# A change to a kernel

A Trainium2 kernel in raw Bass. Each change is traced through the code before it is run; then its result is given, and at the end why.

## The inputs

From the reference program:

~~~python
D_MODEL = 2048
BATCH = 1
SEQ = 256
DEPTH = 1
CHUNK = 64
EPS = 1e-6
POOL_WIDTH = 1024
POOL_WINDOWS = (2, 4, 8, 16)
N_POOL_GROUPS = 4
POOL_GROUP = POOL_WIDTH // N_POOL_GROUPS
N_Q_HEADS = 16
N_KV_HEADS = 4
HEAD_DIM = 64
ATTN_WIDTH = N_Q_HEADS * HEAD_DIM
KV_WIDTH = N_KV_HEADS * HEAD_DIM
WINDOW = 128
WINDOW_CHUNKS = WINDOW // CHUNK
CONV_WIDTH = 1024
CONV_KERNEL = 31
N_BRANCHES = 3
IN_SPLITS = (POOL_WIDTH, POOL_WIDTH, ATTN_WIDTH, KV_WIDTH, KV_WIDTH, ATTN_WIDTH,
             CONV_WIDTH, CONV_WIDTH, CONV_WIDTH, N_BRANCHES * D_MODEL)
IN_WIDTH = 2 * POOL_WIDTH + 2 * ATTN_WIDTH + 2 * KV_WIDTH + 3 * CONV_WIDTH + N_BRANCHES * D_MODEL
kernel_name = "hybrid_pool_swa_conformer_parallel"
_drawn_inputs = setup_inputs
def setup_inputs(seed: int = 0) -> dict:
    key = jax.random.key(seed)
    ks = jax.random.split(key, 20)
    f32 = jnp.float32
    def nrm(k, shape, scale):
        return jax.random.normal(k, shape, f32) * scale
    L, D = DEPTH, D_MODEL
    return {
        "x": nrm(ks[0], (BATCH, SEQ, D), 1.0),
        "c": nrm(ks[1], (BATCH, D), 1.0),
        "norm_g": 1.0 + nrm(ks[2], (L, D), 0.05),
        "w_ada": nrm(ks[3], (L, D, 3 * D), 0.5 * D ** -0.5),
        "b_ada": nrm(ks[4], (L, 3 * D), 0.01),
        "w_in": nrm(ks[5], (L, D, IN_WIDTH), D ** -0.5),
        "pool_w": nrm(ks[6], (L, N_POOL_GROUPS, POOL_GROUP, POOL_GROUP), POOL_GROUP ** -0.5),
        "pool_scale": 1.0 + nrm(ks[7], (L, POOL_WIDTH), 0.1),
        "attn_sink": nrm(ks[8], (L, N_Q_HEADS), 1.0),
        "conv_dw": nrm(ks[9], (L, CONV_KERNEL, CONV_WIDTH), CONV_KERNEL ** -0.5),
        "conv_dw_b": nrm(ks[10], (L, CONV_WIDTH), 0.01),
        "conv_ln_g": 1.0 + nrm(ks[11], (L, CONV_WIDTH), 0.05),
        "conv_ln_b": nrm(ks[12], (L, CONV_WIDTH), 0.01),
        "conv_pw": nrm(ks[13], (L, CONV_WIDTH, CONV_WIDTH), CONV_WIDTH ** -0.5),
        "w_branch_pool": nrm(ks[14], (L, POOL_WIDTH, D), POOL_WIDTH ** -0.5),
        "w_branch_attn": nrm(ks[15], (L, ATTN_WIDTH, D), ATTN_WIDTH ** -0.5),
        "w_branch_conv": nrm(ks[16], (L, CONV_WIDTH, D), CONV_WIDTH ** -0.5),
        "w_out": nrm(ks[17], (L, D, D), D ** -0.5),
        "final_g": 1.0 + nrm(ks[18], (D,), 0.05),
    }
def setup_inputs(seed=0):
    import zlib
    import numpy as np
    out = dict(_drawn_inputs(seed))
    spreads = {}
    factors = {'norm_g': 6.072,
     'b_ada': 8.0,
     'pool_scale': 5.814,
     'attn_sink': 8.0,
     'conv_dw_b': 64.0,
     'conv_ln_g': 49.522,
     'conv_ln_b': 200.0}
    for name, (base, spread) in spreads.items():
        noise = np.random.default_rng([zlib.crc32(name.encode()), seed]).standard_normal(out[name].shape)
        drawn = base * np.exp(spread * noise) if base else spread * noise
        out[name] = __import__('jax').numpy.asarray(drawn.astype(out[name].dtype))
    for name, factor in factors.items():
        out[name] = (out[name] * factor).astype(out[name].dtype)
    return out
~~~

## The kernel

This version passes the check below. Parts that the changes do not touch are left out, as marked.

~~~python
import concourse.bass as bass
from concourse import mybir
from contextlib import ExitStack
P = 128
D_MODEL, SEQ = 2048, 256
TH = SEQ // P
KT = D_MODEL // P
COLS = 512
PK = 4
RING = 4
EPS = 1e-6
BRANCH = 1024
BT = BRANCH // P
TAPS = 31
HEADS, KV_HEADS, HEAD_DIM = 16, 4, 64
GROUP = HEADS // KV_HEADS
CHUNK = 64
WINDOWS = (2, 4, 8, 16)
PAD = 16
SLOT = TAPS - 1 + SEQ
COL_POOL_U, COL_POOL_Z, COL_Q, COL_KV, COL_ATTN_Z = 0, 1024, 2048, 3072, 3584
COL_CONV_A, COL_CONV_B, COL_CONV_Z, COL_GATES = 4608, 5632, 6656, 7680
MASKED = -1e30
V_NORM_G, V_B_ADA, V_POOL_SCALE, V_DW_B, V_LN_G, V_LN_B, V_ROWS = 0, 16, 64, 72, 80, 88, 96
CHUNKS = [("a0", 4), ("b0", 4), ("a1", 4), ("b1", 4), ("u0", 4), ("u1", 4), ("zp0", 4), ("zp1", 4),
# ... lines 26 to 30 left out
OPEN = ("a0", "b0", "a1", "b1", "u0", "u1", "zp0")
QUARTERS = 4
WIDTH = len(OPEN)
OPENING = WIDTH * QUARTERS
STAY = 2
NUM, CHUNK_OF, END = {}, {}, {}
# ... lines 37 to 46 left out
M_END = _m
LOADS = [(_kind, 0, _i) for _kind in ("scale", "shift") for _i in range(4)]
for _k in range(QUARTERS):
    for _j in range(WIDTH):
        LOADS += [("weights", WIDTH * _k + _j, 0)]
        if _k + 1 < QUARTERS and 2 <= _j < 6:
            LOADS += [("shift", _k + 1, _j - 2), ("scale", _k + 1, _j - 2)]
GATE_AFTER = (112, 113, 115, 116, 118, 119, 121, 122, 124, 125, 127, 128, 130, 131, 133, 134)
for _m in range(OPENING, M_END):
    LOADS += [("weights", _m, 0)]
    if _m in GATE_AFTER:
        LOADS += [("gate", *divmod(GATE_AFTER.index(_m), 4))]
LOAD_OF = {load: g for g, load in enumerate(LOADS)}
RAWS = 6
SLOT_OF, BEFORE = [], []
_last = {_s: -1 for _s in range(RAWS)}
for _g in range(len(LOADS)):
    _s = _g % RAWS if _g <= LOAD_OF["weights", WIDTH * (QUARTERS - 1), 0] else min(range(RING), key=_last.get)
    SLOT_OF.append(_s)
    BEFORE.append(_last[_s])
    _last[_s] = _g
def load_of(m):
    return LOAD_OF["weights", m, 0]
def landed(g):
    return 16 * sum(s == SLOT_OF[g] for s in SLOT_OF[:g + 1])
def shifts(g):
    return sum(load[0] == "shift" for load in LOADS[:g + 1])
def raws(g):
    return g + 1 - shifts(g)
TAPS_AT = {m: 4 for m in range(26, 88)}
QUAD = 32
def program(nc, a, out):
    F32 = mybir.dt.float32
    F32R = mybir.dt.float32r
    ALU = mybir.AluOpType
    ACT = mybir.ActivationFunctionType
    AX = mybir.AxisListType.X
    SHARE = 1280
    base = 16512
    KB = 1024
    def at(name, shape, dt, offset):
        return nc.alloc_sbuf_tensor_at(name, shape, dt, offset=base + offset)
    act_h = at("act_h", [P, KT, SEQ], F32R, 0)
    act_l = at("act_l", [P, KT, SEQ], F32R, 16 * KB)
    wh = at("wh", [P, RING, PK, COLS], F32R, 32 * KB)
    wl = at("wl", [P, RING, PK, COLS], F32R, 64 * KB)
    raw = [at(f"raw{s}", [P, PK, COLS], F32, offset * KB) for s, offset in enumerate((96, 104, 112, 120, 128, 184))]
    square_out = at("square_out", [P, D_MODEL], F32, 144 * KB)
    h_tmp = at("h_tmp", [P, PK, SEQ], F32, 136 * KB)
    x_chan = at("x_chan", [P, KT, SEQ], F32, 144 * KB)
    x_tok = at("x_tok", [P, TH, D_MODEL], F32, 160 * KB)
    ada_sums = at("ada_sums", [P, COLS], F32, 176 * KB)
    shift_rows = at("shift_rows", [P, COLS], F32, 178 * KB)
    c_wide = at("c_wide", [P, KT, QUAD], F32, 180 * KB)
    part = {name: at(f"part_{name}", [P, TH, COLS], F32, offset * KB)
            for name, offset in (("a1", 192), ("b1", 196), ("u0", 160), ("u1", 164), ("zp0", 140))}
# ... lines 103 to 137 left out
    ones = at("ones", [P, P], F32, 200 * KB + 512)
# ... lines 139 to 141 left out
    gate_sums = at("gate_sums", [P, COLS], F32, 201 * KB + 2944)
# ... lines 143 to 146 left out
    c_act = small[:, 0:16]
# ... lines 148 to 152 left out
    mod_shift = small[:, 56:60]
# ... lines 154 to 164 left out
    with ctx:
        def bank(name, shape):
            return ctx.enter_context(nc.psum_tensor(name, shape, F32))
        def sem(name):
            return ctx.enter_context(nc.semaphore(name))
        acc = [bank("acc_even", [P, TH, COLS]), bank("acc_odd", [P, TH, COLS])]
        pa = bank("side_a", [P, 2 * COLS])
        pb = bank("side_b", [P, 2 * COLS])
        pa_tok = pa[:, :].rearrange("p (h c) -> p h c", h=TH)
        pb_tok = pb[:, :].rearrange("p (h c) -> p h c", h=TH)
        x_loaded = [sem("x_low_loaded"), sem("x_high_loaded")]
        vec_loaded, tap_loaded = sem("vec_loaded"), sem("tap_loaded")
        c_loaded, sink_loaded, pool_w_loaded = sem("c_loaded"), sem("sink_loaded"), sem("pool_w_loaded")
        gate_b_loaded, x_res_loaded, final_loaded = sem("gate_b_loaded"), sem("x_res_loaded"), sem("final_loaded")
        stored = sem("stored")
        loaded = [sem(f"loaded_{s}") for s in range(RAWS)]
        high_done = sem("high_done")
        raw_done = sem("raw_done")
        shift_done = sem("shift_done")
        used = sem("used")
        acc_free = [sem("acc_even_free"), sem("acc_odd_free")]
        pool_chain, dve_chain = sem("pool_chain"), sem("dve_chain")
        ident_ready, consts_ready, pads_ready = sem("ident_ready"), sem("consts_ready"), sem("pads_ready")
        counts_ready = sem("counts_ready")
        vec_t, vec_ready, c_ready = sem("vec_transposed"), sem("vec_ready"), sem("c_ready")
        c_spread = sem("c_spread")
        first_loaded, first_high, first_low = sem("first_half_loaded"), sem("first_half_high"), sem("first_half_low")
        part_copied, part_added, part_done = sem("part_copied"), sem("part_added"), sem("part_done")
        part_silu = sem("part_silu")
        var_ready, root_ready = sem("var_ready"), sem("root_ready")
        x_squared, x_scaled = sem("x_squared"), sem("x_scaled")
        x_t, x_copied = sem("x_transposed"), sem("x_copied")
        shift_copied = sem("shift_copied")
        mod_t, mod_ready = sem("mod_transposed"), sem("mod_ready")
        h_full, h_high, h_ready = sem("h_full"), sem("h_high"), sem("h_ready")
        glu_ready, glu_t, glu_copied = sem("glu_ready"), sem("glu_transposed"), sem("glu_copied")
        conv_dve, ln_partial = sem("conv_dve"), sem("ln_partial")
# ... lines 202 to 227 left out
        SOURCE = {"a0": (w_in, COL_CONV_A), "a1": (w_in, COL_CONV_A + COLS), "b0": (w_in, COL_CONV_B),
# ... lines 229 to 241 left out
        def freed(name):
            return acc_free[NUM[name] % 2], NUM[name] // 2 + 1
        def sums_of(name):
            return acc[NUM[name] % 2] if name in NUM else pa_tok
        PARTS = WIDTH - STAY
        part_banks = [pa[:, 0:COLS], pa[:, COLS:2 * COLS], pb[:, COLS:2 * COLS]]
        def part_turn(m, h):
            return 2 * (PARTS * (m // WIDTH) + m % WIDTH - STAY) + h
        def scale_columns(q):
            return pb[:, 1:1 + PK] if q else pb[:, COLS:COLS + PK]
        def x_side(b):
            return acc[b % 2][:, :, :].rearrange("p h (t s) -> p (h t) s", s=SEQ)
        UNITS = 2 * KV_HEADS
        PAIRS = GROUP // 2
        def unit_pair(u):
            return u // 4
        def unit_heads(u):
            for n in range(GROUP):
                j = n // PAIRS
                yield n, j, 2 * unit_pair(u) + j, PAIRS * (u // 2 % 2) + n % PAIRS
        def score_step(u):
            return 71 + 2 * u
        @block.sync
        def _(sp):
            sp.dma_start(c_in, a["c"][0].rearrange("(p k) -> p k", k=KT)).then_inc(c_loaded, 16)
            for g, (kind, q, i) in enumerate(LOADS):
                if g == 1:
                    for h in range(TH):
                        sp.dma_start(x_tok[:, h, :], x_rows[:, h, :]).then_inc(x_loaded[h], 16)
                before = BEFORE[g]
                if before >= 0 and LOADS[before][0] == "shift":
                    sp.wait_ge(shift_done, shifts(before))
                elif before >= 0:
                    sp.wait_ge(raw_done, raws(before))
                if kind == "weights":
                    name, piece, _ = CHUNK_OF[q]
                    w, col = SOURCE[name]
                    k0 = PK * piece
                else:
                    w, k0 = w_ada, PK * i
                    col = COLS * q + {"shift": 0, "scale": D_MODEL, "gate": 2 * D_MODEL}[kind]
                first = 0
                if g == load_of(0):
                    first = PK // 2
                    sp.dma_start(raw[SLOT_OF[g]][:, 0:first, :], w[:, k0:k0 + first, col:col + COLS]
                                 ).then_inc(first_loaded, 16)
                sp.dma_start(raw[SLOT_OF[g]][:, first:PK, :], w[:, k0 + first:k0 + PK, col:col + COLS]
                             ).then_inc(loaded[SLOT_OF[g]], 16)
            for h in range(TH):
                sp.wait_ge(out_ready, h + 1)
                sp.dma_start(out_rows[:, h, 0:SHARE], x_res[:, h, 0:SHARE]).then_inc(stored, 16)
            sp.wait_ge(stored, 16 * 2 * TH)
        @block.gpsimd
        def _(pool):
            count = [0]
            def chained(ins):
                count[0] += 1
                ins.then_inc(pool_chain, 1)
                pool.wait_ge(pool_chain, count[0])
            chained(nc.gpsimd.memset(ident[:, :], 0.0))
            nc.gpsimd.affine_select(out=ident[:, :], in_=ident[:, :], compare_op=ALU.not_equal, fill=1.0,
                                    base=0, pattern=[[-1, P]], channel_multiplier=1).then_inc(ident_ready, 1)
            for row, name, rows in ((V_NORM_G, "norm_g", 16), (V_B_ADA, "b_ada", 48),
                                    (V_POOL_SCALE, "pool_scale", 8), (V_DW_B, "conv_dw_b", 8),
                                    (V_LN_G, "conv_ln_g", 8), (V_LN_B, "conv_ln_b", 8)):
                pool.dma_start(vec_rows[row:row + rows, :], a[name][0].rearrange("(r p) -> r p", p=P)
                               ).then_inc(vec_loaded, 16)
            tap_view = a["conv_dw"][0].rearrange("k (t c) -> (k t) c", c=P)
            for i in range(2):
                pool.dma_start(tap_rows[0:124, i, :], tap_view[124 * i:124 * (i + 1), :]).then_inc(tap_loaded, 16)
            pool.dma_start(sinks, a["attn_sink"][0, :].partition_broadcast(P)).then_inc(sink_loaded, 16)
            nc.gpsimd.iota(inv_count[:, 3, :], pattern=[[1, PAD]], base=1, channel_multiplier=0,
                           allow_small_or_imprecise_dtypes=True).then_inc(counts_ready, 1)
            nc.gpsimd.memset(ones[:, :], 1.0)
            chained(nc.gpsimd.memset(mask[:, :], 0.0))
            nc.gpsimd.memset(mask[0:CHUNK, CHUNK:P], MASKED)
            nc.gpsimd.memset(mask[0:CHUNK, P + 3 * CHUNK:P + 4 * CHUNK], MASKED)
            nc.gpsimd.memset(mask[CHUNK:P, P:P + CHUNK], MASKED).then_inc(consts_ready, 1)
            pool.wait_ge(h_ready, KT)
            pool.dma_start(pool_w[:, :, :, :], a["pool_w"][0].rearrange("g (k p) n -> p g k n", p=P)
                           ).then_inc(pool_w_loaded, 16)
            nc.gpsimd.memset(conv_slots[:, 2:BT + 2, 0:TAPS - 1], 0.0)
            nc.gpsimd.memset(pool_in[:, :, 0:PAD], 0.0).then_inc(pads_ready, 1)
            pool.wait_ge(used, END["pw1"])
            pool.dma_start(x_res[:, :, :], x_rows).then_inc(x_res_loaded, 16)
            pool.dma_start(final_rows[:, :], a["final_g"].partition_broadcast(P)).then_inc(final_loaded, 16)
            pool.wait_ge(y_t, 6)
            pool.dma_start(gate_rows[:, :], a["b_ada"][0, 2 * D_MODEL:3 * D_MODEL].partition_broadcast(P)
                           ).then_inc(gate_b_loaded, 16)
        @block.scalar
        def _(act):
            def split(m):
                if m < M_END:
                    g = load_of(m)
                    act.wait_ge(loaded[SLOT_OF[g]], landed(g))
                    if m >= RING:
                        act.wait_ge(used, m - RING + 1)
                    nc.scalar.activation(wh[:, m % RING], raw[SLOT_OF[g]][:, :, :], ACT.Copy).then_inc(high_done, 1)
            def evacuate(name, dst, func):
                act.wait_ge(used, END[name])
                nc.scalar.activation(dst, sums_of(name)[:, :, :], func).then_inc(acc_free[NUM[name] % 2], 1)
            def spread(dst, src, ready, count, signal):
                act.wait_ge(ready, count)
                nc.scalar.activation(dst, src, ACT.Copy).then_inc(signal, 1)
            def by_tiles(bank_):
                return bank_[:, :].rearrange("p (t s) -> p t s", t=4)
            act.wait_ge(c_loaded, 16)
            nc.scalar.activation(c_act, c_in, ACT.Silu).then_inc(c_ready, 1)
            for h in range(TH):
                act.wait_ge(x_loaded[h], 16)
                if h:
                    act.wait_ge(x_squared, h)
                nc.scalar.activation(square_out[:, :], x_tok[:, h, :], ACT.Square,
                                     accum_out=x_sum[:, h:h + 1]).then_inc(x_squared, 1)
            act.wait_ge(var_ready, 1)
            nc.scalar.activation(x_rstd, x_var, ACT.Sqrt).then_inc(root_ready, 1)
            for b in range(4):
                spread(x_chan[:, 4 * b:4 * b + 4, :], x_side(b), x_t, b + 1, x_copied)
            def copy_shift(q):
                spread(shift_rows[:, :], pb[:, 0:COLS], shift_done, 4 * (q + 1), shift_copied)
            def first_split(half):
                g = load_of(0)
                tiles = slice(PK // 2 * half, PK // 2 * (half + 1))
                if half:
                    act.wait_ge(loaded[SLOT_OF[g]], landed(g))
                else:
                    act.wait_ge(first_loaded, 16)
                nc.scalar.activation(wh[:, 0, tiles, :], raw[SLOT_OF[g]][:, tiles, :], ACT.Copy
                                     ).then_inc(high_done if half else first_high, 1)
            def modulate_tile(t):
                act.wait_ge(mod_ready, 1)
                nc.scalar.activation(act_h[:, t, :], x_chan[:, t, :], ACT.Identity, scale=mod_scale[:, t:t + 1],
                                     bias=mod_shift[:, t:t + 1]).then_inc(h_high, 1)
            def modulate(q):
                act.wait_ge(mod_ready, q + 1)
                act.wait_ge(h_ready, PK * q)
                for t in range(PK):
                    last = nc.scalar.activation(h_tmp[:, t, :], x_chan[:, PK * q + t, :], ACT.Identity,
                                                scale=mod_scale[:, t:t + 1], bias=mod_shift[:, t:t + 1])
                last.then_inc(h_full, 1)
                act.wait_ge(h_full, q)
                nc.scalar.activation(act_h[:, PK * q:PK * q + PK, :], h_tmp[:, :, :], ACT.Copy).then_inc(h_high, PK)
            def keep(m):
                act.wait_ge(used, m + 1)
                for h in range(TH):
                    nc.scalar.activation(part[CHUNK_OF[m][0]][:, h, :], part_banks[part_turn(m, h) % 3], ACT.Copy
                                         ).then_inc(part_copied, 1)
# ... lines 389 to 415 left out
            def softmax_exp(u):
                width = P * (u % 2 + 1)
                act.wait_ge(max_ready, u + 1)
                for g in range(GROUP):
                    cols = slice(g * width, (g + 1) * width)
                    nc.scalar.activation(probs[:, cols], probs[:, cols], ACT.Exp, bias=neg_max[:, g:g + 1],
                                         accum_out=denom[:, g:g + 1])
                nc.scalar.activation(sink_exp, sink_exp, ACT.Exp).then_inc(exp_done, 1)
            def copy_probs(u):
                width = COLS * (u % 2 + 1)
                act.wait_ge(probs_td, u + 1)
                nc.scalar.activation(probs_t[:, :, :].rearrange("p k c -> p (k c)")[:, 0:width],
                                     pb[:, 0:width], ACT.Copy).then_inc(probs_copied, 1)
            def take_q(i):
                name = f"q{i}"
                act.wait_ge(used, END[name])
                for h in range(TH):
                    last = nc.scalar.activation(
                        q_tok[:, h, :].rearrange("p (g k d) -> p k g d", k=2, g=GROUP),
                        sums_of(name)[:, h, :].rearrange("p (k g d) -> p k g d", k=2, g=GROUP), ACT.Copy)
                last.then_inc(acc_free[NUM[name] % 2], 1)
            def gate_sigmoid(name, buffer, merges):
                if merges:
                    act.wait_ge(merged_ready, merges)
                evacuate(name, gate_sig[buffer][:, :, :], ACT.Sigmoid)
            def square_result(j, h, ready):
                act.wait_ge(res_ready, ready)
                if j or h:
                    act.wait_ge(res_squared, TH * j + h)
                nc.scalar.activation(square_dump, x_res[:, h, bass.ts(j, COLS)], ACT.Square,
                                     accum_out=out_sums[:, 4 * h + j:4 * h + j + 1]).then_inc(res_squared, 1)
            for m in range(OPENING - WIDTH - RING + 1, M_END):
# ... lines 448 to 465 left out
                if m in (35, 37):
                    b = (m - 35) // 2
                    act.wait_ge(y_t, 1 + b)
                    for t in range(4):
                        k = 4 * b + t
                        last = nc.scalar.activation(y_h[:, k, :], (pb, pa)[b][:, bass.ts(t, SEQ)], ACT.Copy,
                                                    scale=vec[:, V_POOL_SCALE + k:V_POOL_SCALE + k + 1])
                    last.then_inc(y_high, 1)
                if m == 59:
                    evacuate("za0", zs_attn[:, :, 0:COLS], ACT.Silu)
# ... lines 476 to 518 left out
                if m == 99:
                    act.wait_ge(ln_scaled, 1)
                    for t in range(BT):
                        last = nc.scalar.activation(conv_slots[:, t, 0:SEQ], conv_slots[:, t, 0:SEQ], ACT.Silu,
                                                    scale=vec[:, V_LN_G + t:V_LN_G + t + 1],
                                                    bias=vec[:, V_LN_B + t:V_LN_B + t + 1])
                    last.then_inc(ln_silu, 1)
                if m == 100:
                    act.wait_ge(ln_silu, 1)
# ... lines 528 to 550 left out
        def _(dve):
            count = [0]
            def chained(ins):
                count[0] += 1
                ins.then_inc(dve_chain, 1)
                dve.wait_ge(dve_chain, count[0])
            def split(m):
                if m < M_END:
                    dve.wait_ge(high_done, m + 1)
                    nc.vector.tensor_tensor(wl[:, m % RING], raw[SLOT_OF[load_of(m)]][:, :, :],
                                            wh[:, m % RING].bitcast(F32), ALU.subtract).then_inc(raw_done, 1)
            def low_halves(number, dst_h, dst_l, src):
                dve.wait_ge(y_high, number)
                nc.vector.tensor_tensor(dst_l, src[:, :].rearrange("p (t s) -> p t s", t=4),
                                        dst_h.bitcast(F32), ALU.subtract).then_inc(y_ready, 1)
            def inverse_root(root, var, tmp, number):
                dve.wait_ge(root_ready, number)
                chained(nc.vector.reciprocal(root, root))
                chained(nc.vector.scalar_tensor_tensor(tmp, root, -0.5, root, ALU.mult, ALU.mult))
                chained(nc.vector.tensor_tensor(tmp, tmp, var, ALU.mult))
                chained(nc.vector.scalar_tensor_tensor(root, tmp, 1.5, root, ALU.add, ALU.mult))
            def vectors():
                dve.wait_ge(vec_t, 1)
                nc.vector.tensor_copy(vec[:, :], pa[:, 0:V_ROWS])
                nc.vector.tensor_copy(taps[:, :].rearrange("p (i r) -> p i r", i=2),
                                      pa[:, 128:640].rearrange("p (i r) -> p i r", i=2)[:, :, 0:124]
                                      ).then_inc(vec_ready, 1)
                dve.wait_ge(vec_ready, 1)
                scale_b = vec[:, V_B_ADA + KT:V_B_ADA + 2 * KT]
                chained(nc.vector.tensor_scalar(scale_b, scale_b, 1.0, None, ALU.add))
            def scale_piece(q, i):
                g = LOAD_OF["scale", q, i]
                if q and i == 0:
                    dve.wait_ge(mod_t, q)
                dve.wait_ge(loaded[SLOT_OF[g]], landed(g))
                if i:
                    dve.wait_ge(raw_done, raws(LOAD_OF["scale", q, i - 1]))
                for t in range(PK):
                    src, column = raw[SLOT_OF[g]][:, t, :], c_act[:, PK * i + t:PK * i + t + 1]
                    if i == 0 and t == 0:
                        last = nc.vector.tensor_scalar(ada_sums[:, :], src, column, None, ALU.mult)
                    else:
                        last = nc.vector.scalar_tensor_tensor(ada_sums[:, :], src, column, ada_sums[:, :],
                                                              ALU.mult, ALU.add)
                    if t < PK - 1:
                        chained(last)
                last.then_inc(raw_done, 1)
            def first_split_rest():
                tiles = slice(PK // 2, PK)
                dve.wait_ge(high_done, 1)
                nc.vector.tensor_tensor(wl[:, 0, tiles, :], raw[SLOT_OF[load_of(0)]][:, tiles, :],
                                        wh[:, 0, tiles, :].bitcast(F32), ALU.subtract).then_inc(raw_done, 1)
            def first_split_tile(t):
                dve.wait_ge(first_high, 1)
                nc.vector.tensor_tensor(wl[:, 0, t, :], raw[SLOT_OF[load_of(0)]][:, t, :], wh[:, 0, t, :].bitcast(F32),
                                        ALU.subtract).then_inc(first_low, 1)
            def modulation_columns(q):
                k = PK * q
                dve.wait_ge(mod_t, q + 1)
                if q:
                    dve.wait_ge(h_high, PK * q)
                chained(nc.vector.tensor_tensor(mod_scale, scale_columns(q), vec[:, V_B_ADA + KT + k:V_B_ADA + KT + k + 4],
                                                ALU.add))
                nc.vector.tensor_tensor(mod_scale, mod_scale, vec[:, V_NORM_G + k:V_NORM_G + k + 4], ALU.mult)
                groups = pb[:, 0:COLS].rearrange("p (t g r) -> p t g r", t=PK, g=PK)[:, :, :, 0]
                chained(nc.vector.tensor_reduce(mod_shift, groups, AX, ALU.add))
                nc.vector.tensor_tensor(mod_shift, mod_shift, vec[:, V_B_ADA + k:V_B_ADA + k + 4], ALU.add
                                        ).then_inc(mod_ready, 1)
            def hidden_tile(t):
                dve.wait_ge(mod_ready, 1)
                chained(nc.vector.tensor_scalar(h_tmp[:, t, :], x_chan[:, t, :], mod_scale[:, t:t + 1],
                                                mod_shift[:, t:t + 1], ALU.mult, ALU.add))
                dve.wait_ge(h_high, t + 1)
                nc.vector.tensor_tensor(act_l[:, t, :], h_tmp[:, t, :], act_h[:, t, :].bitcast(F32), ALU.subtract
                                        ).then_inc(h_ready, 1)
            def hidden_low(q):
                dve.wait_ge(h_high, PK * (q + 1))
                nc.vector.tensor_tensor(act_l[:, PK * q:PK * q + PK, :], h_tmp[:, :, :],
                                        act_h[:, PK * q:PK * q + PK, :].bitcast(F32), ALU.subtract).then_inc(h_ready, PK)
            def add_part(m):
                total = part[CHUNK_OF[m][0]]
                dve.wait_ge(used, m + 1)
                dve.wait_ge(part_copied, 2 * PARTS)
                for h in range(TH):
                    nc.vector.tensor_tensor(total[:, h, :], part_banks[part_turn(m, h) % 3], total[:, h, :], ALU.add
                                            ).then_inc(part_added, 1)
            def last_part(name):
                total = part[name][:, :, :]
                dve.wait_ge(used, END[name])
                dve.wait_ge(part_added, 4 * PARTS)
                ins = nc.vector.tensor_tensor(total, sums_of(name)[:, :, :], total, ALU.add)
                if name in NUM:
                    ins.then_inc(acc_free[NUM[name] % 2], 1)
                    dve.wait_ge(*freed(name))
                    nc.vector.engine_nop().then_inc(part_done, 1)
                else:
                    ins.then_inc(part_done, 1)
            dve.wait_ge(c_ready, 1)
            nc.vector.tensor_copy(c_wide[:, :, :], c_act.unsqueeze(2).broadcast_to([P, KT, QUAD])).then_inc(c_spread, 1)
            scale_piece(0, 0)
            dve.wait_ge(x_squared, 2)
            nc.vector.tensor_scalar(x_var, x_sum, 1.0 / D_MODEL, EPS, ALU.mult, ALU.add).then_inc(var_ready, 1)
            dve.wait_ge(var_ready, 1)
            inverse_root(x_rstd, x_var, newton, 1)
            for h in range(TH):
                last = nc.vector.tensor_scalar(x_tok[:, h, :], x_tok[:, h, :], x_rstd[:, h:h + 1], None, ALU.mult)
            last.then_inc(x_scaled, 1)
            scale_piece(0, 1)
            scale_piece(0, 2)
# ... lines 660 to 716 left out
            def pool_windows(i):
                dve.wait_ge(u_copied, i + 1)
                for g in (2 * i, 2 * i + 1):
# ... lines 720 to 735 left out
                    if g == 2 * i:
                        chained(last)
                last.then_inc(mixed_ready, 1)
            def pool_gated(i):
                half = zs_pool[:, :, bass.ts(i, COLS)]
                dve.wait_ge(pool_mm, i + 1)
                if i:
                    dve.wait_ge(*freed("zp1"))
                else:
                    dve.wait_ge(part_silu, 2)
                nc.vector.tensor_tensor(half, (pb_tok, pa_tok)[i], pool_silu[i][:, :, :], ALU.mult
                                        ).then_inc(pool_z_used, 1)
            def score_max(u):
# ... lines 749 to 759 left out
                else:
                    dve.wait_ge(sink_loaded, 16)
                    dve.wait_ge(consts_ready, 1)
                nc.vector.scalar_tensor_tensor(masked, scores, HEAD_DIM ** -0.5,
                                               shown.unsqueeze(1).broadcast_to([P, GROUP, width]),
                                               ALU.mult, ALU.add).then_inc(scores_read, 1)
                dve.wait_ge(scores_read, u + 1)
                chained(nc.vector.tensor_reduce(row_max, masked, AX, ALU.max))
# ... lines 768 to 770 left out
            def denominators(u):
                dve.wait_ge(exp_done, u + 1)
                chained(nc.vector.tensor_tensor(denom, denom, sink_exp, ALU.add))
                nc.vector.reciprocal(inv_den, denom).then_inc(denom_ready, 1)
            def attend(u):
                h = u % 2
                dve.wait_ge(pv_done, u + 1)
                dve.wait_ge(denom_ready, u + 1)
                dve.wait_ge(*freed(f"za{unit_pair(u)}"))
                for n, _, hkv, g in unit_heads(u):
                    z = zs_attn[:, h, bass.ts(hkv * GROUP + g, HEAD_DIM)]
                    last = nc.vector.scalar_tensor_tensor(z, pb[:, bass.ts(n, HEAD_DIM)], inv_den[:, n:n + 1], z,
                                                          ALU.mult, ALU.mult)
                last.then_inc(attn_ready, 1)
            def merge(branch, j):
                name = "b" + branch + str(j)
# ... lines 787 to 795 left out
                else:
                    nc.vector.tensor_tensor(gates, sums_of(name)[:, :, :], gates, ALU.mult
                                            ).then_inc(acc_free[NUM[name] % 2], 1)
                    dve.wait_ge(*freed(name))
                    nc.vector.tensor_tensor(total, total, gates, ALU.add).then_inc(merged_ready, 1)
            def gate_piece(q, i):
                g = LOAD_OF["gate", q, i]
                dve.wait_ge(loaded[SLOT_OF[g]], landed(g))
                if q and i == 0:
                    dve.wait_ge(gate_rows_mm, q)
                for t in range(PK):
# ... lines 807 to 809 left out
                    else:
                        if t:
                            dve.wait_ge(gate_summed, 12 * q + 3 * i + t)
                        else:
                            dve.wait_ge(raw_done, raws(LOAD_OF["gate", q, i - 1]))
                        last = nc.vector.scalar_tensor_tensor(gate_sums[:, :], src, column, gate_sums[:, :],
                                                              ALU.mult, ALU.add)
                    last.then_inc(gate_summed if t < PK - 1 else raw_done, 1)
            def residual(j):
                name, cols = f"o{j}", bass.ts(j, COLS)
                dve.wait_ge(used, END[name])
                if j:
                    dve.wait_ge(res_ready, j)
                nc.vector.tensor_tensor(out_tmp[:, :, :], sums_of(name)[:, :, :],
                                        gate_rows[:, cols].unsqueeze(1).broadcast_to([P, TH, COLS]), ALU.mult
                                        ).then_inc(acc_free[NUM[name] % 2], 1)
                dve.wait_ge(*freed(name))
                nc.vector.tensor_tensor(x_res[:, :, cols], x_res[:, :, cols], out_tmp[:, :, :], ALU.add
                                        ).then_inc(res_ready, 1)
            def scale_result(j):
                cols = bass.ts(j, COLS)
                if j == 0:
                    dve.wait_ge(final_loaded, 16)
                dve.wait_ge(res_squared, TH * (j + 1))
                nc.vector.tensor_tensor(x_res[:, :, cols], x_res[:, :, cols],
                                        final_rows[:, cols].unsqueeze(1).broadcast_to([P, TH, COLS]), ALU.mult)
            taps_done = 0
            for m in range(OPENING - WIDTH - RING + 1, M_END):
# ... lines 838 to 853 left out
                if m in (36, 38):
                    b = (m - 36) // 2
                    dve.wait_ge(y_high, 1 + b)
                    for t in range(4):
                        k = 4 * b + t
                        last = nc.vector.scalar_tensor_tensor(y_l[:, k, :], (pb, pa)[b][:, bass.ts(t, SEQ)],
                                                              vec[:, V_POOL_SCALE + k:V_POOL_SCALE + k + 1],
                                                              y_h[:, k, :].bitcast(F32), ALU.mult, ALU.subtract)
                    last.then_inc(y_ready, 1)
                if m in (88, 91):
                    b = (m - 88) // 3
# ... lines 865 to 882 left out
                if m == 98:
                    dve.wait_ge(ln_sq_summed, 1)
                    nc.vector.tensor_scalar(ln_stat[:, :], pa[:, COLS:COLS + SEQ], 1.0 / BRANCH, EPS,
                                            ALU.mult, ALU.add).then_inc(var_ready, 1)
                    dve.wait_ge(var_ready, 2)
                    inverse_root(ln_rstd[:, :], ln_stat[:, :], ln_newton[:, :], 2)
# ... lines 889 to 905 left out
                if m in (116, 122, 128, 134):
# ... lines 907 to 909 left out
                    row = gate_rows[:, bass.ts(q, COLS)]
                    nc.vector.tensor_tensor(row, row, pa[:, 0:COLS], ALU.add).then_inc(gate_added, 1)
                if m in (131, 133, 135, 137):
                    j = (m - 131) // 2
# ... lines 914 to 938 left out
            for h in range(TH):
                rest = x_res[:, h, cols]
                dve.wait_ge(tile_summed, h + 1)
                chained(nc.vector.tensor_tensor(out_tmp[:, h, :], sums_of("o3")[:, h, :], gate_rows[:, cols],
                                                ALU.mult))
                nc.vector.tensor_tensor(rest, rest, out_tmp[:, h, :], ALU.add).then_inc(res_ready, 1)
                dve.wait_ge(res_squared, 3 * TH + h + 1)
                total = out_sum[:, h:h + 1]
                chained(nc.vector.tensor_reduce(total, out_sums[:, 4 * h:4 * h + 4], AX, ALU.add))
                nc.vector.tensor_scalar(total, total, 1.0 / D_MODEL, EPS, ALU.mult, ALU.add).then_inc(var_ready, 1)
                chained(nc.vector.tensor_tensor(rest, rest, final_rows[:, cols], ALU.mult))
                dve.wait_ge(var_ready, 3 + h)
# ... lines 951 to 955 left out
        def _(pe):
            def products(lhs_h, lhs_l, k, slot, i, sums, h, begin, end):
                tokens = slice(P * h, P * (h + 1))
                xh, xl = lhs_h[:, k, tokens], lhs_l[:, k, tokens]
                nc.tensor.matmul(sums, xh, wh[:, slot, i, :], start=begin, stop=False)
                nc.tensor.matmul(sums, xh, wl[:, slot, i, :], start=False, stop=False)
                return nc.tensor.matmul(sums, xl, wh[:, slot, i, :], start=False, stop=end)
            def piece(lhs_h, lhs_l, k0, m, sums, first, last):
                pe.wait_ge(raw_done, raws(load_of(m)))
                for i in range(PK):
                    for h in range(TH):
                        ins = products(lhs_h, lhs_l, k0 + i, m % RING, i, sums[:, h, :], h,
                                       first and i == 0, last and i == PK - 1)
                ins.then_inc(used, 1)
            def first_piece(sums):
                for i in range(PK):
                    pe.wait_ge(h_ready, i + 1)
                    if i < PK // 2:
                        pe.wait_ge(first_low, i + 1)
                    if i == PK // 2:
                        pe.wait_ge(raw_done, raws(load_of(0)))
                    for h in range(TH):
                        ins = products(act_h, act_l, i, 0, i, sums[:, h, :], h, i == 0, False)
                ins.then_inc(used, 1)
            def transpose4(dst, src, ready):
                for t in range(4):
                    for h in range(TH):
                        ins = nc.tensor.transpose(dst[:, SEQ * t + P * h:SEQ * t + P * (h + 1)],
                                                  src(h, t), ident[:, :])
                ins.then_inc(ready, 1)
            def block_of(buf, col=0):
                return lambda h, t: buf[:, h, col + P * t:col + P * (t + 1)]
            def shift_piece(q, i):
                g = LOAD_OF["shift", q, i]
                pe.wait_ge(loaded[SLOT_OF[g]], landed(g))
                if q and i == 0:
                    pe.wait_ge(mod_ready, q)
                for t in range(PK):
                    rows = slice(QUAD * t, QUAD * (t + 1))
                    ins = nc.tensor.matmul(pb[rows, 0:COLS], c_wide[:, PK * i + t, :], raw[SLOT_OF[g]][:, t, :],
                                           start=(i == 0), stop=(i == 3), tile_position=(0, QUAD * t))
                ins.then_inc(shift_done, 1)
            def scale_sums(q):
                pe.wait_ge(raw_done, raws(LOAD_OF["scale", q, 3]))
                pe.wait_ge(consts_ready, 1)
                for t in range(PK):
                    ins = nc.tensor.matmul(scale_columns(q)[:, t:t + 1], ada_sums[:, P * t:P * (t + 1)], ones[:, 0:1],
                                           start=True, stop=True)
                return ins
            def modulation(q):
                pe.wait_ge(shift_copied, q + 1)
                for t in range(PK):
                    ins = nc.tensor.transpose(pb[:, P * t:P * (t + 1)], shift_rows[:, P * t:P * (t + 1)], ident[:, :])
                if q:
                    ins = scale_sums(q)
                ins.then_inc(mod_t, 1)
            def halves(m):
                pe.wait_ge(raw_done, raws(load_of(m)))
                for h in range(TH):
                    turn = part_turn(m, h)
                    if 3 <= turn < 3 + 2 * PARTS:
                        pe.wait_ge(part_copied, turn - 2)
                    elif turn >= 3:
                        pe.wait_ge(part_added, turn - 2 - 2 * PARTS)
                    for i in range(PK):
                        ins = products(act_h, act_l, PK * (m // WIDTH) + i, m % RING, i, part_banks[turn % 3], h,
                                       i == 0, i == PK - 1)
                ins.then_inc(used, 1)
            def x_transposes(b):
                if b >= 2:
                    pe.wait_ge(x_copied, b - 1)
                dst = x_side(b)
                for t in range(4):
                    for h in range(TH):
                        ins = nc.tensor.transpose(dst[:, t, P * h:P * (h + 1)],
                                                  x_tok[:, h, COLS * b + P * t:COLS * b + P * (t + 1)], ident[:, :])
                ins.then_inc(x_t, 1)
# ... lines 1033 to 1042 left out
            pe.wait_ge(tap_loaded, 16 * 2)
            nc.tensor.transpose(pa[:, 0:V_ROWS], vec_rows[0:V_ROWS, :], ident[0:V_ROWS, 0:V_ROWS])
            nc.tensor.transpose(pa[:, 128:252], tap_rows[0:124, 0, :], ident[0:124, 0:124])
            nc.tensor.transpose(pa[:, 384:508], tap_rows[0:124, 1, :], ident[0:124, 0:124]).then_inc(vec_t, 1)
            shift_piece(0, 2)
            scale_sums(0)
            shift_piece(0, 3)
            modulation(0)
            pe.wait_ge(x_copied, 4)
            pe.wait_ge(vec_ready, 1)
            for k in range(QUARTERS - 1):
                if k:
                    pe.wait_ge(h_ready, PK * (k + 1))
                for j in range(WIDTH):
                    m = WIDTH * k + j
                    if m == 0:
                        first_piece(sums_of(OPEN[0]))
                    elif j < STAY:
                        piece(act_h, act_l, PK * k, m, sums_of(OPEN[j]), k == 0, False)
                    else:
                        halves(m)
                    if 1 <= j < 5:
                        shift_piece(k + 1, j - 1)
                    if j == 5:
                        modulation(k + 1)
            pe.wait_ge(h_ready, KT)
            def pool_mix(i):
                pe.wait_ge(mixed_ready, i + 1)
                pe.wait_ge(pool_w_loaded, 16)
                pe.wait_ge(u_copied, i + 1)
                dst = (pb, pa)[i]
                for h in range(TH):
                    for gg in range(2):
                        g = 2 * i + gg
                        for k in range(2):
                            lo = PAD + P * h
                            ins = nc.tensor.matmul(dst[:, COLS * h + SEQ * gg:COLS * h + SEQ * (gg + 1)],
                                                   pool_in[:, 2 * g + k, lo:lo + P], pool_w[:, g, k, :],
                                                   start=(k == 0), stop=(k == 1))
                ins.then_inc(pool_mm, 1)
            def unit_scores(u):
                h = u % 2
                width = P * (h + 1)
                if u:
                    pe.wait_ge(scores_read, u)
                pe.wait_ge(q_copied, 1 + min(u, 1))
                pe.wait_ge(k_copied, 1)
                for n, j, hkv, g in sorted(unit_heads(u), key=lambda head: (head[3], head[1])):
                    rows = slice(HEAD_DIM * j, HEAD_DIM * (j + 1))
                    ins = nc.tensor.matmul(pa[:, SEQ * n:SEQ * n + width], q_chan[rows, unit_pair(u), g, P * h:P * (h + 1)],
                                           k_chan[rows, unit_pair(u), 0:width], start=True, stop=True)
                ins.then_inc(scores_done, 1)
            def unit_transpose(u):
                h = u % 2
                width = P * (h + 1)
                pe.wait_ge(exp_done, u + 1)
                if u:
                    pe.wait_ge(attn_ready, u)
                for kt in range(h + 1):
                    for g in range(GROUP):
                        ins = nc.tensor.transpose(pb[:, COLS * kt + P * g:COLS * kt + P * (g + 1)],
                                                  probs[:, g * width + P * kt:g * width + P * (kt + 1)], ident[:, :])
                ins.then_inc(probs_td, 1)
            def unit_values(u):
                h = u % 2
                pe.wait_ge(probs_copied, u + 1)
                for n, _, hkv, _ in unit_heads(u):
                    for kt in range(h + 1):
                        ins = nc.tensor.matmul(pb[:, HEAD_DIM * n:HEAD_DIM * (n + 1)],
                                               probs_t[:, kt, P * n:P * (n + 1)],
                                               kv_tok[:, kt, SEQ + HEAD_DIM * hkv:SEQ + HEAD_DIM * (hkv + 1)],
                                               start=(kt == 0), stop=(kt == h))
                ins.then_inc(pv_done, 1)
            def column_sums(dst, ready):
                nc.tensor.matmul(dst, ones[:, :], ln_stat[:, :], start=True, stop=True).then_inc(ready, 1)
            for m in range(OPENING - WIDTH, M_END - RING):
                name, i, pieces = CHUNK_OF[m]
# ... lines 1120 to 1207 left out
                if m in (114, 120, 126, 132):
                    q = (m - 114) // 6
                    pe.wait_ge(raw_done, raws(LOAD_OF["gate", q, 3]))
                    if q:
                        pe.wait_ge(gate_added, q)
# ... lines 1213 to 1234 left out
_INPUTS = ["x", "c", "norm_g", "w_ada", "b_ada", "w_in", "pool_w", "pool_scale", "attn_sink", "conv_dw",
           "conv_dw_b", "conv_ln_g", "conv_ln_b", "conv_pw", "w_branch_pool", "w_branch_attn",
           "w_branch_conv", "w_out", "final_g"]
def kernel(**inputs):
# ... lines 1239 to 1243 left out
    for name in _INPUTS:
        array = np.ascontiguousarray(inputs[name])
        arrays[f"in_{name}"] = array
        args[name] = nc.dram_tensor(f"in_{name}", array.shape, mybir.dt.from_np(array.dtype),
                                    kind="ExternalInput").ap()
    out = nc.dram_tensor("out", (1, SEQ, D_MODEL), mybir.dt.float32, kind="ExternalOutput").ap()
# ... lines 1250 to 1253 left out
~~~

## The check

Each version is built for the chip and then run in the instruction-level simulator with its race detector on. The run must end, and the outputs must be finite and agree with the reference within bounds. A version can fail by a data race, a semaphore race, a deadlock, NaN or inf, wrong values, a read of memory that it has not written, or a refusal by the build. The simulator fills memory that was never written with NaN and refuses most reads of bytes that still belong to an earlier tile.

## Change 1, to the kernel above

~~~diff
--- before.py
+++ after.py
@@ -71,6 +71,12 @@
     return 16 * sum(s == SLOT_OF[g] for s in SLOT_OF[:g + 1])
 def shifts(g):
     return sum(load[0] == "shift" for load in LOADS[:g + 1])
+def by_pool(load):
+    return load[0] == "shift" and load[1] > 0 and load[2] < 2
+def pool_shifts(g):
+    return sum(by_pool(load) for load in LOADS[:g + 1])
+def pe_shifts(g):
+    return shifts(g) - pool_shifts(g)
 def raws(g):
     return g + 1 - shifts(g)
 TAPS_AT = {m: 4 for m in range(26, 88)}
@@ -180,7 +186,7 @@
         loaded = [sem(f"loaded_{s}") for s in range(RAWS)]
         high_done = sem("high_done")
         raw_done = sem("raw_done")
-        shift_done = sem("shift_done")
+        shift_done, pool_summed = sem("shift_done"), sem("shift_summed_by_pool")
         used = sem("used")
         acc_free = [sem("acc_even_free"), sem("acc_odd_free")]
         pool_chain, dve_chain = sem("pool_chain"), sem("dve_chain")
@@ -269,8 +275,10 @@
                     for h in range(TH):
                         sp.dma_start(x_tok[:, h, :], x_rows[:, h, :]).then_inc(x_loaded[h], 16)
                 before = BEFORE[g]
-                if before >= 0 and LOADS[before][0] == "shift":
-                    sp.wait_ge(shift_done, shifts(before))
+                if before >= 0 and by_pool(LOADS[before]):
+                    sp.wait_ge(pool_summed, pool_shifts(before))
+                elif before >= 0 and LOADS[before][0] == "shift":
+                    sp.wait_ge(shift_done, pe_shifts(before))
                 elif before >= 0:
                     sp.wait_ge(raw_done, raws(before))
                 if kind == "weights":
@@ -317,6 +325,25 @@
             nc.gpsimd.memset(mask[0:CHUNK, CHUNK:P], MASKED)
             nc.gpsimd.memset(mask[0:CHUNK, P + 3 * CHUNK:P + 4 * CHUNK], MASKED)
             nc.gpsimd.memset(mask[CHUNK:P, P:P + CHUNK], MASKED).then_inc(consts_ready, 1)
+            pool.wait_ge(consts_ready, 1)
+            pool.wait_ge(c_ready, 1)
+            for q in range(1, QUARTERS):
+                if q > 1:
+                    pool.wait_ge(mod_t, q)
+                for i in range(2):
+                    g = LOAD_OF["shift", q, i]
+                    pool.wait_ge(loaded[SLOT_OF[g]], landed(g))
+                    for t in range(PK):
+                        src, column = raw[SLOT_OF[g]][:, t, :], c_act[:, PK * i + t:PK * i + t + 1]
+                        dst = src if i or t else gate_sums[:, :]
+                        last = nc.gpsimd.tensor_tensor(dst, src, column.broadcast_to([P, COLS]), ALU.mult)
+                        if i or t:
+                            chained(last)
+                            last = nc.gpsimd.tensor_tensor(gate_sums[:, :], gate_sums[:, :], src, ALU.add)
+                        if t < PK - 1:
+                            chained(last)
+                    last.then_inc(pool_summed, 1)
+                    pool.wait_ge(pool_summed, 2 * q - 1 + i)
             pool.wait_ge(h_ready, KT)
             pool.dma_start(pool_w[:, :, :, :], a["pool_w"][0].rearrange("g (k p) n -> p g k n", p=P)
                            ).then_inc(pool_w_loaded, 16)
@@ -358,7 +385,7 @@
             for b in range(4):
                 spread(x_chan[:, 4 * b:4 * b + 4, :], x_side(b), x_t, b + 1, x_copied)
             def copy_shift(q):
-                spread(shift_rows[:, :], pb[:, 0:COLS], shift_done, 4 * (q + 1), shift_copied)
+                spread(shift_rows[:, :], pb[:, 0:COLS], shift_done, pe_shifts(LOAD_OF["shift", q, 3]), shift_copied)
             def first_split(half):
                 g = load_of(0)
                 tiles = slice(PK // 2 * half, PK // 2 * (half + 1))
@@ -614,6 +641,8 @@
                 nc.vector.tensor_tensor(mod_scale, mod_scale, vec[:, V_NORM_G + k:V_NORM_G + k + 4], ALU.mult)
                 groups = pb[:, 0:COLS].rearrange("p (t g r) -> p t g r", t=PK, g=PK)[:, :, :, 0]
                 chained(nc.vector.tensor_reduce(mod_shift, groups, AX, ALU.add))
+                if q:
+                    chained(nc.vector.tensor_tensor(mod_shift, mod_shift, pb[:, 1 + PK:1 + 2 * PK], ALU.add))
                 nc.vector.tensor_tensor(mod_shift, mod_shift, vec[:, V_B_ADA + k:V_B_ADA + k + 4], ALU.add
                                         ).then_inc(mod_ready, 1)
             def hidden_tile(t):
@@ -988,12 +1017,13 @@
             def shift_piece(q, i):
                 g = LOAD_OF["shift", q, i]
                 pe.wait_ge(loaded[SLOT_OF[g]], landed(g))
-                if q and i == 0:
+                first = 2 if q else 0
+                if q and i == first:
                     pe.wait_ge(mod_ready, q)
                 for t in range(PK):
                     rows = slice(QUAD * t, QUAD * (t + 1))
                     ins = nc.tensor.matmul(pb[rows, 0:COLS], c_wide[:, PK * i + t, :], raw[SLOT_OF[g]][:, t, :],
-                                           start=(i == 0), stop=(i == 3), tile_position=(0, QUAD * t))
+                                           start=(i == first), stop=(i == 3), tile_position=(0, QUAD * t))
                 ins.then_inc(shift_done, 1)
             def scale_sums(q):
                 pe.wait_ge(raw_done, raws(LOAD_OF["scale", q, 3]))
@@ -1007,7 +1037,11 @@
                 for t in range(PK):
                     ins = nc.tensor.transpose(pb[:, P * t:P * (t + 1)], shift_rows[:, P * t:P * (t + 1)], ident[:, :])
                 if q:
-                    ins = scale_sums(q)
+                    scale_sums(q)
+                    pe.wait_ge(pool_summed, pool_shifts(LOAD_OF["shift", q, 3]))
+                    for t in range(PK):
+                        ins = nc.tensor.matmul(pb[:, 1 + PK + t:2 + PK + t], gate_sums[:, P * t:P * (t + 1)], ones[:, 0:1],
+                                               start=True, stop=True)
                 ins.then_inc(mod_t, 1)
             def halves(m):
                 pe.wait_ge(raw_done, raws(load_of(m)))
@@ -1061,7 +1095,7 @@
                         piece(act_h, act_l, PK * k, m, sums_of(OPEN[j]), k == 0, False)
                     else:
                         halves(m)
-                    if 1 <= j < 5:
+                    if 3 <= j < 5:
                         shift_piece(k + 1, j - 1)
                     if j == 5:
                         modulation(k + 1)
~~~

### Trace

1. The hunks in order.
- New helpers `by_pool`, `pool_shifts`, `pe_shifts`: shift loads with q>0 and i<2 are counted apart.
- New semaphore `pool_summed`.
- Sync: reuse of a `raw` slot waits on `pool_summed` or on `shift_done` with `pe_shifts`.
- Pool: a new loop reads `raw`, `c_act`, writes `raw` in place and `gate_sums`; waits on `consts_ready`, `c_ready`, `mod_t`, `loaded`, `pool_summed`.
- ACT `copy_shift`: wait count from `pe_shifts`.
- DVE `modulation_columns`: adds `pb[:, 5:9]` into `mod_shift` for q>0.
- PE `shift_piece`: `first` is 2 for q>0 (`mod_ready` wait, `start`).
- PE `modulation`: four matmuls of `gate_sums` with `ones` into `pb[:, 5:9]`; `mod_t` moves to the last.
- PE loop: `shift_piece` at j=3,4 only.

2. Load numbers. g=0..3 are scale(0,·), 4..7 shift(0,·). For k=0: w0=8, w1=9, w2=10, shift(1,0)=11, scale(1,0)=12, w3=13, shift(1,1)=14, scale(1,1)=15, w4=16, shift(1,2)=17, scale(1,2)=18, w5=19, shift(1,3)=20, scale(1,3)=21, w6=22. Each quarter adds 15. `load_of(21)`=53, so up to g=53 the slot is g%6 and `BEFORE[g]`=g-6. The Pool loads are 11, 14, 26, 29, 41, 44, in slots 5, 2, 2, 5, 5, 2.

3. Do the counts match the increments?
- `shift_done`: four increments for q=0, then two per quarter. `pe_shifts(7)`=4, `pe_shifts(20)`=8-2=6, `pe_shifts(35)`=12-4=8, `pe_shifts(50)`=16-6=10. `copy_shift` waits 4, 6, 8, 10, exactly the totals. Sync for before=17 waits 7-2=5, the increment of `shift_piece(1,2)`.
- `pool_summed`: one per Pool load. `2*q-1+i` gives 1,2 / 3,4 / 5,6. Sync: g=17 waits 1, g=20 waits 2, g=50 waits 6. PE `modulation` waits `pool_shifts(20)`=2, then 4, 6. Each value belongs to one instruction of one engine.
- `raws` uses the unchanged `shifts`; Pool never increments `raw_done`.
- Pool waits `landed(g)` on the slot's semaphore. The next DMA into that slot waits for `pool_summed`, so one DMA is in flight per semaphore and the full count means landed.

4. Pool's own ordering. Trip i=0, t=0: `dst` is `gate_sums`, the product is `chained` by `t < PK - 1`. Trips t=1,2: product in place into `src`, chained; add, chained. Trip t=3: product chained; the add carries `pool_summed`, and `pool.wait_ge(pool_summed, 2 * q - 1 + i)` follows. Trip i=1, t=0 takes the `i or t` branch and adds onto the sum after that wait. No instruction gets two increments. The Trainium skill, "GPSIMD Engine Reference", warns that consecutive Pool instructions are no barrier; every dependent pair here has a semaphore wait between them. `c_act` is written by ACT with `c_ready`, which Pool awaits. All operands are fp32 in SBUF, none in PSUM; the stride-0 column is a source with shape [128, 512].

5. Does the in-place write to `raw` meet another access? The slot is written by the DMA before (`loaded` wait) and after (`pool_summed` wait on the last add, behind chained products). PE no longer reads pieces i=0,1 for q>0, since j-1 is 2 or 3. No other printed reader exists.

6. `gate_sums` early: who else owns those bytes? It lies at 201 KB+2944 = 208768 to 210816. `ones` ends at 200 KB+1024 = 205824; `part["b1"]` ends at 200 KB. No printed tensor overlaps. The allocations in lines 103 to 146 are partly left out, so a reuse of those bytes by an unprinted tensor cannot be tested. First write: Pool t=0, under the name `gate_sums`, covering all 512 columns, before PE reads it behind `pool_summed`. Overwrite for the next quarter: `pool.wait_ge(mod_t, q)`. `mod_t` is 1 after `modulation(0)` and q after `modulation(q-1)`, whose last matmul now reads `gate_sums`; matmuls complete in program order per the Trainium skill, "PSUM — Partial Sum Buffer". The later DVE `gate_piece` waits on loads after m=112, which sync issues only after splits that waited on `used` far past `modulation(3)`.

7. Columns 5..8 of `pb`. The transposes fill columns 0..511; `groups` reads column 128t+32g, that is 0, 32, 64, ... `scale_columns(q)` is 1..4. Columns 5..8 hit neither. The new matmuls use `start=True` in bank 0: this clears written-bits, not data, and no group is open there, because the shift group ended and was copied (`shift_copied`) before the transposes. DVE reads after `mod_t` q+1, which now follows all twelve PE writes. The new add has one PSUM input, follows a chained reduce and is chained itself. The next PE write to bank 0 is `shift_piece(q+1, 2)`, which waits `mod_ready` q+1; the removed wait at i=0 moves with `first`. `halves` uses only `pb[:, COLS:]`, the other bank.

8. Values. PE piece i, tile t contributes the sum over p of `c_act[p, 4i+t]` times `raw[p, t, n]`. Pool forms the same products for i=0,1 and sums over t and i per partition; the matmul with `ones[:, 0:1]` sums over p and puts channel 128t+p' at partition p', column 5+t, the layout of `mod_shift[:, t]`. The PE group starts at i=2 with `start=True` in each quadrant and accumulates i=3. All sixteen tiles are counted once; q=0 is untouched.

9. Can the new waits close a cycle?
- q=1: Pool needs load 11 (before=5, `shift_done` 2) and load 14 (before=8, first split); neither needs Pool's new loop. Load 17 then needs `pool_summed` 1, load 20 needs 2. PE reaches `shift_piece(1,2)` after m=3 (load 13) and `shift_piece(1,3)` after m=4 (load 16). Both are met.
- Later release by PE: load 23 (w7) needs `shift_piece(1,2)` at j=3, load 26 needs j=4, the same positions as before.
- q=2: Pool waits `mod_t` 2, from `modulation(1)` at j=5 of k=0, which needs loads up to 21 and `shift_copied`. Sync first depends on Pool's q=2 sums at load 32 (before=26). Loads 22..31 are not held by these sums, so w6 to w10 flow. `mod_t` 2 needs no load past 22, so it arrives. q=3 repeats with 15 added.
- ACT and DVE call order for the opening is left out; their wait values map to the same PE positions as before (`copy_shift(q)` still follows `shift_piece(q,3)`). A split of w5 (load 19) now sits behind `pool_summed` 1, which needs load 11 and, for q>1, `mod_t`, where the old wait was `mod_ready` on PE, an event later than `mod_t`.
- Pool's later `h_ready` KT wait comes after `modulation(3)`, which follows all Pool sums, so `pads_ready` and `pool_w_loaded` are not delayed into a cycle.

10. No fault shows in the printed lines: counts agree, waits are met, values are complete. The riskiest new access is Pool's overwrite of `gate_sums` while PE may read the previous quarter, closed by `pool.wait_ge(mod_t, q)` with `mod_t` on the last of those matmuls. The open risks are an unprinted tensor sharing the bytes of `gate_sums` during the opening, which would give a race, and the broadcast operand on Pool, on which the Trainium skill does not say more. The version is expected to pass.

Verdict before the run: it passes the check (chance of passing: 77 in 100).

### Result

The version passed the check. It also gave the right result on a Trainium2 chip.

## Why change 1 passed

A near version failed with a data race:

~~~text
RaceCondition: Serialization hazard (Pool instruction with Q7 core 0 writing SBUF partitions 64-79 then Pool instruction with Q7 core 4 writing SBUF partitions 64-79): the earlier instruction is Pool instruction #22 and engine Pool is only synchronized with Pool instructions through #19 when the current instruction issues; two Q7 cores both reading, or both writing, the same 16 SBUF partitions at the same time can corrupt data and hang the Pool engine (seen on trn2 hardware). Make the Pool engine wait for the earlier instruction's completion before it issues the current one.
Earlier instruction:
[cut]
~~~

From that version to this one:

~~~diff
--- before.py
+++ after.py
@@ -326,4 +326,5 @@
             nc.gpsimd.memset(mask[0:CHUNK, P + 3 * CHUNK:P + 4 * CHUNK], MASKED)
             nc.gpsimd.memset(mask[CHUNK:P, P:P + CHUNK], MASKED).then_inc(consts_ready, 1)
+            pool.wait_ge(consts_ready, 1)
             pool.wait_ge(c_ready, 1)
             for q in range(1, QUARTERS):
~~~

The weak point is Pool's step from the mask memsets into the new loop. The message states the deciding rule: two Q7 cores must not write the same 16 partitions at once, even when the tensors differ.

It names #22, with Pool synchronized only through #19. That fits `chained(nc.gpsimd.memset(mask[:, :], 0.0))` as #19 and three unchained memsets after it. So #22 is likely `memset(mask[CHUNK:P, P:P + CHUNK], MASKED)`, which starts at partition 64. The later instruction is likely the first 128-partition product into `gate_sums`.

#22 increments `consts_ready`, so `pool.wait_ge(consts_ready, 1)` holds the loop until that memset completes. Without it, Pool waits only on `c_ready` and load 11. Load 11 follows `shift_done` 2, which PE raises before its printed `consts_ready` wait in `scale_sums(0)`.

In the original kernel the same memset was followed by `pool.wait_ge(h_ready, KT)`, which lies downstream of that PE wait.

The message has core 0 writing partitions 64-79 and forbids two writers. The near version on the chip: not run.

The trace in hindsight. Steps 3 to 9 carried the forecast with semaphore counts that recount correctly, but the trace missed the deciding wait. Step 1 lists `consts_ready`, and no step tests it. Step 4 orders only pairs inside the loop and skips the partition-64 memset just before it. Step 10 names the `mod_t` wait as the riskiest place.

One detail is false. Step 9 says "w6 to w10 flow", but loads 22..31 hold w6 to w11 (w11 is load 31). Step 7's "`halves` uses only `pb[:, COLS:]`" holds only within `pb`: `part_banks` also names both banks of `pa`, which does not touch columns 5..8.

Step 6 (unprinted allocations) and step 9 (ACT and DVE call order) rested on left-out lines. The passing check and the right chip result settle both open doubts of step 10: no overlap on `gate_sums` was reported, and Pool accepts the broadcast operand.

To carry over. When new Pool compute is inserted after existing Pool instructions, check whether any earlier one that Pool is not yet synchronized with starts at a different partition, as `mask[CHUNK:P, ...]` does.
